# A change to a kernel

A Trainium2 kernel in raw Bass. Each change is traced through the code before it is run; then its result is given, and at the end why.

## The inputs

From the reference program:

~~~python
D_MODEL = 1024
BATCH = 1
SEQ = 512
DEPTH = 2
MEM_LEN = 256
Q_BLOCK = 128
MAX_GROUPS = 8
N_BRANCHES = 4
BRANCH_WIDTH = 256
MLA_HEADS = 4
MLA_NOPE = 64
MLA_ROPE = 32
MLA_V = 64
MLA_Q_RANK = 384
MLA_KV_RANK = 256
ROPE_THETA = 10000.0
SB_HEADS = 4
SB_HEAD_DIM = 64
FOX_HEADS = 4
FOX_HEAD_DIM = 64
MEM_HEADS = 4
MEM_HEAD_DIM = 64
MERGE_RANK = 128
RMS_EPS = 1e-6
LN_EPS = 1e-5
DEEPNORM_ALPHA = (2 * DEPTH) ** 0.25
DEEPNORM_BETA = (8 * DEPTH) ** -0.25
IN_SPLITS = (
    MLA_Q_RANK,
    MLA_KV_RANK,
    MLA_ROPE,
    3 * SB_HEADS * SB_HEAD_DIM,
    3 * FOX_HEADS * FOX_HEAD_DIM,
    FOX_HEADS,
    MEM_HEADS * MEM_HEAD_DIM,
    N_BRANCHES * BRANCH_WIDTH,
    MERGE_RANK,
)
IN_WIDTH = sum(IN_SPLITS)
HEAD_DIM = 64
GRID_W = 64
NQ_A = 4
NKV_A = 2
NQ_B = 4
NKV_B = 2
NH_C = 4
NQ_D = 4
NKV_D = 2
DIFF_DIM = HEAD_DIM // 2
BRANCH_W = 4 * HEAD_DIM
D_MIX = 4 * BRANCH_W
WINDOW = 128
NA_KH = 8
NA_KW = 16
EPS = 1e-6
NEG_INF = -1e30
_drawn_inputs = setup_inputs
def setup_inputs(seed=0):
    out = dict(first_inputs(seed))
    for name, value in second_inputs(seed + 1).items():
        if name != "x":
            out[name + "_2"] = value
    return out
def setup_inputs(seed=0):
    import zlib
    import numpy as np
    out = dict(_drawn_inputs(seed))
    spreads = {}
    factors = {'mem': 5.462,
     'mla_q_norm': 8.0,
     'mla_w_qb': 4.766,
     'mla_kv_norm': 8.0,
     'mla_w_kvb': 3.329,
     'fox_forget_bias': 3.524,
     'w_mem_kv': 5.187,
     'norm_g_2': 4.154,
     'qn_a_2': 8.0,
     'kn_a_2': 8.0,
     'sink_b_2': 8.0,
     'rpb_c_2': 8.0,
     'lam_q2_2': 4.734,
     'lam_k2_2': 8.0,
     'subln_d_2': 8.0,
     'final_g_2': 2.779}
    for name, (base, spread) in spreads.items():
        noise = np.random.default_rng([zlib.crc32(name.encode()), seed]).standard_normal(out[name].shape)
        drawn = base * np.exp(spread * noise) if base else spread * noise
        out[name] = __import__('jax').numpy.asarray(drawn.astype(out[name].dtype))
    for name, factor in factors.items():
        out[name] = (out[name] * factor).astype(out[name].dtype)
    return out
~~~

## The kernel

This version passes the check below. Parts that the changes do not touch are left out, as marked.

~~~python
from contextlib import ExitStack
import numpy as np
import concourse.bass as bass
import concourse.mybir as mybir
F32 = mybir.dt.float32
F32R = mybir.dt.float32r
I32 = mybir.dt.int32
ALU = mybir.AluOpType
ACT = mybir.ActivationFunctionType
AXX = mybir.AxisListType.X
P = 128
S = 512
D = 1024
# ... lines 14 to 18 left out
CONST_COLS = {}
# ... lines 20 to 91 left out
        self.sem, self.n, self.todo, self.seen, self.serial = sem, 0, [], {}, False
    def wait(self, tokens):
        for t in tokens:
            if t is None:
                continue
            if isinstance(t, (list,)):
                self.wait(t)
                continue
            sem, value = t
            if self.seen.get(id(sem), 0) < value:
                self.seen[id(sem)] = value
                self.todo.append(("w", sem, value))
    def op(self, fn, *after, inc=True):
        self.wait(after)
        if self.serial and self.n:
            self.wait([(self.sem, self.n)])
        if inc:
            self.n += 1
        self.todo.append(("i", fn, self.sem if inc else None))
        return (self.sem, self.n) if inc else None
    def dma(self, out, in_, sem, *after, slow=False):
        self.wait(after)
        sem[1] += 16
        s = sem[0]
        self.todo.append(("i", lambda e: e.dma_start(out, in_, allow_slow_non_contiguous=slow).then_inc(s, 16), None))
        return (s, sem[1])
# ... lines 118 to 127 left out
        self.ap, self.free, self.busy = ap, [], False
# ... lines 129 to 131 left out
    def take(self):
        for _ in self.bufs:
            b = self.bufs[self.i % len(self.bufs)]
            self.i += 1
            if not b.busy:
                break
        assert not b.busy
        b.busy = True
        was, b.free = b.free, []
        return b, was
    @staticmethod
    def give(b, *tokens):
        b.busy = False
        b.free = list(tokens)
# ... lines 146 to 149 left out
def build(nc, ctx, a, out):
    def sb(name, shape, dt=F32):
        return ctx.enter_context(nc.sbuf_tensor(name, shape, dt))
    def semaphore(name):
        return ctx.enter_context(nc.semaphore(name))
    PE, DV, AC, PL, SP = (Queue(semaphore(f"s_{n}")) for n in ("pe", "dve", "act", "pool", "sp"))
    PL.serial = True
    nsem = [0]
    def dsem():
        nsem[0] += 1
        return [semaphore(f"d{nsem[0]}"), 0]
    cst = sb("cst", [P, CONSTS.shape[1]])
    xh, xl = sb("xh", [P, 8, S], F32R), sb("xl", [P, 8, S], F32R)
    yh, yl = sb("yh", [P, 8, S], F32R), sb("yl", [P, 8, S], F32R)
    wr = sb("wr", [P, 2, 2048])
    wh, wl = sb("wh", [P, 2, 2048], F32R), sb("wl", [P, 2, 2048], F32R)
    setA = sb("setA", [P, 5120])
    setB = sb("setB", [P, 4096])
# ... lines 168 to 170 left out
    tmpz, nwt = sb("tmpz", [P, S]), sb("nwt", [P, S])
    tbias = sb("tbias", [P, 2, 896])
    tabs = sb("tabs", [P, 2, S])
    par = sb("par", [P, 96])
    small = sb("small", [P, 24, 4])
    fwh, fwl = sb("fwh", [P, 8, 36], F32R), sb("fwl", [P, 8, 36], F32R)
    banks = [ctx.enter_context(nc.psum_tensor(f"pb{i}", [P, S], F32)) for i in range(8)]
    def C(name, p0=0, p1=P):
        lo, hi = CONST_COLS[name]
        return cst[p0:p1, lo:hi]
# ... lines 181 to 184 left out
    SC = Ring([b[:, :] for b in banks[2:5]])
    TR = Ring([b[:, :] for b in banks[5:7]])
    OB = Ring([b[:, :] for b in banks[7:8]])
    TM = Ring([tmp[:, i, :] for i in range(3)])
    TA = Ring([tmp[:, i, :] for i in range(3, 6)])
    ALL = Ring([])
    ALL.bufs = G.bufs + SC.bufs + TR.bufs + OB.bufs
    GR = [ALL]
# ... lines 193 to 195 left out
    U = Ring([u[:, 0, :, :], u[:, 1, :, :]])
# ... lines 197 to 199 left out
        return nc.dram_tensor(name, (S, D), F32, kind="Internal").ap().rearrange("(t p) c -> p t c", p=P)
    def act(out_, in_, f, *after, scale=1.0, bias=None, accum=None):
        b = C("zero", 0, in_.shape[0]) if bias is None else bias
        kw = {} if accum is None else {"accum_out": accum}
        return AC.op(lambda e: e.activation(out_, in_, f, bias=b, scale=scale, **kw), *after)
    def copy(E, out_, in_, *after):
        if E is AC:
            return AC.op(lambda e: e.copy(out_, in_), *after)
        return E.op(lambda e: e.tensor_copy(out_, in_), *after)
    def tt(E, out_, x, y, op, *after):
        return E.op(lambda e: e.tensor_tensor(out_, x, y, op), *after)
    def ts(E, out_, x, s1, s2, op0, op1, *after):
        if op1 is None:
            return E.op(lambda e: e.tensor_scalar(out_, x, s1, None, op0), *after)
        return E.op(lambda e: e.tensor_scalar(out_, x, s1, s2, op0, op1), *after)
    def stt(out_, x, s, y, op0, op1, *after):
        return DV.op(lambda e: e.scalar_tensor_tensor(out_, x, s, y, op0, op1), *after)
    def mm(out_, l, r, start, stop, *after, inc=None, skip=False):
        return PE.op(lambda e: e.matmul(out_, l, r, start=start, stop=stop, skip_group_check=skip), *after,
                     inc=stop if inc is None else inc)
    def trans(out_, in_, n, *after, inc=False):
        return PE.op(lambda e: e.transpose(out_, in_, C("ident", 0, n)), *after, inc=inc)
    d_c = dsem()
    n_head = CONST_COLS["ones"][0]
    t_cst = SP.dma(cst[:, 0:n_head], a["consts"][:, 0:n_head], d_c)
    for q in (PE, DV, AC, PL):
        q.wait([t_cst])
    d_par = dsem()
    with_col = {}
    ncol = [0]
    def param(name, n, src, p0=0, p1=P):
        if name not in with_col:
# ... lines 232 to 271 stand in the diff
        return z
    specs = []
    def wspec(name, kc, cols, pieces):
        specs.append((name, kc, cols, pieces))
    def rows(src):
        return src.rearrange("(k p) c -> p k c", p=P)
    def win(l, c0, c1, name):
        wspec(name, 8, c1 - c0, [((0, 8), (0, c1 - c0), rows(a["w_in"][l][:, c0:c1]))])
    def build_specs():
# ... lines 281 to 304 left out
        for l in range(2):
# ... lines 306 to 317 left out
            for m in range(5):
                c = slice(256 * m, 256 * m + 256) if m < 4 else slice(0, D)
                pieces = []
                for b in (range(3) if m < 4 else (3,)):
# ... lines 322 to 325 left out
                    else:
                        for s in range(2):
# ... lines 328 to 334 stand in the diff
    loaded, halved, used = {}, {}, {}
    def wload():
# ... lines 337 to 340 left out
        name, kc, cols, pieces = specs[j]
        v = wr[:, j % 2, 0:kc * cols].rearrange("p (k c) -> p k c", k=kc)
        for pc in pieces:
            (k0, k1), (c0, c1), src = pc[0:3]
            p0, p1 = pc[3] if len(pc) > 3 else (0, P)
            t = SP.dma(v[p0:p1, k0:k1, c0:c1], src, wsem[j % 2], *(halved[j - 2] if j >= 2 else []))
# ... lines 347 to 353 left out
        name, kc, cols, _ = specs[j]
# ... lines 355 to 358 left out
    def tick():
        if not parts_due:
            return
        j, c0, c1 = parts_due.pop(0)
        r, h_, l_ = (x[:, j % 2, c0:c1] for x in (wr, wh, wl))
        t1 = copy(AC, h_, r, loaded[j], *(used[j - 2] if j >= 2 else []))
        t2 = tt(PL if (c0 // 512) % 2 else DV, l_, r, h_.bitcast(F32), ALU.subtract, t1, loaded[j])
        halved[j] += [t1, t2]
        if not parts_due:
            wload()
    def wnext(name):
        i = st["i"]
        assert specs[i][0] == name, (specs[i][0], name)
        if i == 0:
            wsplit()
        while parts_due:
            tick()
        wsplit()
        st["i"] += 1
        _, kc, cols, _ = specs[i]
        n = kc * cols
        return (i, wh[:, i % 2, 0:n].rearrange("p (k c) -> p k c", k=kc),
                wl[:, i % 2, 0:n].rearrange("p (k c) -> p k c", k=kc), halved[i])
    def wdone(w, t):
        used[w[0]] = [t]
# ... lines 384 to 393 left out
    def drain(g):
        while True:
            try:
                next(g)
            except StopIteration as e:
                return e.value
    def gemm_fm(w, cols, act_h, act_l, ks, after, N=S):
        b, was = GR[0].take()
        M = cols.stop - cols.start
        _, h_, l_, tw = w
        pairs = [(h_[:, k, cols], l_[:, k, cols], act_h[:, k, 0:N], act_l[:, k, 0:N]) for k in ks]
        ps = b.ap[0:M, 0:N]
        t = yield from three(ps, pairs, was, tw, after)
        return b, ps, t
    def gemm_tok(w, tile, cols, act_h, act_l, ks, after, b=None, was=None, off=0):
        _, h_, l_, tw = w
        if b is None:
            b, was = GR[0].take()
        tl = slice(128 * tile, 128 * tile + 128)
        n = cols.stop - cols.start
        ps = b.ap[:, off:off + n]
        pairs = [(act_h[:, k, tl], act_l[:, k, tl], h_[:, k, cols], l_[:, k, cols]) for k in ks]
        t = yield from three(ps, pairs, was, tw, after)
        return b, ps, t
    def split(hout, lout, src, *after, el=None):
        t1 = copy(AC, hout, src, *after)
        t2 = tt(el or DV, lout, src, hout.bitcast(F32), ALU.subtract, t1, *after)
        return [t1, t2]
# ... lines 422 to 428 left out
        t2 = tt(DV, x, rs, rs, ALU.mult, *after)
# ... lines 430 to 432 left out
    def rsqrt_wide(out_, v, dim, after, was):
        t = rsqrt_from(out_, v, 1.0 / dim, "eps6", after, was)
        nb, nwas = TN.take()
        x = nb.ap
        t = tt(DV, x, out_, out_, ALU.mult, t, nwas)
        t = stt(x, v, dim * 1e-6, x, ALU.add, ALU.mult, t)
        t = ts(DV, x, x, -0.5 / dim, 1.5, ALU.mult, ALU.add, t)
        t = tt(DV, out_, out_, x, ALU.mult, t)
        Ring.give(nb, t)
        return t
    def gate(w, ah, al, after):
        ub, was = U.take()
        out_t, held = [], []
# ... lines 446 to 457 left out
        ub.ready = out_t
        wdone(w, (PE.sem, PE.n))
        yield ub
    def run_gen(g):
        last = None
        for x in g:
# ... lines 464 to 470 stand in the diff
            for item in list(later):
                t = item[0].pop(0)()
                if not item[0]:
                    if t is not None:
                        item[1](t)
                    later.remove(item)
# ... lines 477 to 485 left out
        def b_stage(h):
# ... lines 487 to 519 left out
            for n_, (j, s_, a_, b_) in enumerate(plan_):
                end = n_ == len(plan_) - 1
                t = mm(ob.ap[64 * s_:64 * s_ + 64, a_ - 256 * s_:b_ - 256 * s_], vblk(h, j),
                       tb.ap[:, 512 * j + a_:512 * j + b_], s_ not in begun,
# ... lines 524 to 530 stand in the diff
            yield from a_stage(h)
            if prev is not None:
# ... lines 533 to 538 stand in the diff
            W = 128 * (hi - lo)
            sbk, swas = SC.take()
# ... lines 541 to 652 left out
    y_free = []
    ydone = []
# ... lines 655 to 659 left out
        GR[0] = G
        n = m = r = 0
        for _ in main:
# ... lines 663 to 668 left out
        GR[0] = ALL
        for _ in fill:
# ... lines 671 to 675 left out
    def to_features(tile, ntile, ntoks, dh, dl, after, gain=None):
# ... lines 677 to 696 left out
        for half in range(2):
# ... lines 698 to 708 left out
    def advance(gens):
        for g in reversed(gens):
            next(g, None)
# ... lines 712 to 723 left out
        t2 = rsqrt_from(rs, ag[:, 1:2], 1.0, "eps5", t)
        yield
        t2 = newton(rs, ag[:, 1:2], 1.0, 1e-5, s[:, 27:29], t2)
# ... lines 727 to 735 left out
    def rms(i, src_t, gain, t_gain, dst, keep):
# ... lines 737 to 739 left out
        t = act(prob[:, 0, 0:1024], x, ACT.Square, src_t[i], (AC.sem, AC.n), accum=ss)
        t = ts(DV, ms, ss, 1.0 / D, None, ALU.mult, None, t)
        t2 = rsqrt_from(rs, ms, 1.0, "eps6", t)
        yield
        t2 = newton(rs, ms, 1.0, 1e-6, s[:, 33:35], t2)
        keep[i] = stt(dst, x, rs, gain, ALU.mult, ALU.mult, t2, t_gain)
        yield
    d_sp, d_c2 = dsem(), dsem()
# ... lines 748 to 753 stand in the diff
    for i in range(4):
        for _ in tile_features(i, xres[:, i, :], xh, xl, t_xload[i]):
            pass
    t_xs, t_new = list(t_new), []
    PR.bufs[1].free = PT.bufs[0].free = [(PE.sem, PE.n)]
# ... lines 759 to 763 left out
    d_mkv = dsem()
    t_mkv = []
    def project_mem():
# ... lines 767 to 771 left out
        PR.bufs[0].free = [(PE.sem, PE.n)]
        for l in (1, 0):
            for n in range(2):
# ... lines 775 to 781 left out
                for c in range(2):
                    if n == 0:
                        b, ps, t = drain(gemm_fm(w, slice(128 * c, 128 * c + 128), yh, yl, range(8), t_ms, N=256))
# ... lines 785 to 800 left out
    y_free = []
    qA = setA[:, 0:2048].rearrange("p (c s) -> p c s", c=4)
    kA = setA[:, 2048:4096].rearrange("p (c s) -> p c s", c=4)
# ... lines 804 to 809 left out
    def proj_fm(w, dst, scale, xt, free, ready, tz=None):
# ... lines 811 to 827 left out
    def proj_tok(w, dst, xt, free, ready):
# ... lines 829 to 834 left out
        wdone(w, (PE.sem, PE.n))
    def rope(src, n, rot, ct, st_, dst, after, free, tab_t, scale=None):
        b, was = GR[0].take()
        t = mm(b.ap[0:n, :], C(rot, 0, n)[:, 0:n], src, True, True, was, after)
        tb, twas = TM.take()
        t = tt(DV, tb.ap[0:n, :], b.ap[0:n, :], st_, ALU.mult, t, twas, tab_t)
        Ring.give(b, t)
        t2 = tt(DV, src, src, ct, ALU.mult, after, tab_t, t)
        outs = []
        for d, p0 in dst:
# ... lines 845 to 850 left out
    d_res = dsem()
    d_st = dsem()
    t_store = None
    mrh, mrl = sb("mrh", [P, S], F32R), sb("mrl", [P, S], F32R)
    d_fw, d_z = dsem(), dsem()
    fw_free = []
    freeA, freeB = [], []
    t_xready = t_xs
# ... lines 859 to 875 stand in the diff
        magic = float(1.5 * 2 ** 23)
        for shift in (1 << 22, 1 << 11, 1):
            per = TWO_PI * shift
            parts, rest = [], per
# ... lines 880 to 891 left out
        t1 = act(sin1, ang, ACT.Sin, t)
        t2 = act(red, ang, ACT.Sin, t, scale=0.5)
# ... lines 894 to 899 stand in the diff
            t = ts(DV, lam[:, l:l + 1], lam[:, l:l + 1], -1.0, -li, ALU.mult, ALU.add, t)
# ... lines 901 to 907 stand in the diff
        rB = []
        w = wnext("mq")
        for _ in proj_fm(w, qB, 0.125, t_xready, freeB, rB):
# ... lines 911 to 919 stand in the diff
        rB += t_mkv
# ... lines 921 to 925 left out
        att = attention(range(4), mem_range, sa, lambda h, j: mv[:, j, 64 * h:64 * h + 64],
                        out_gated(6, u3, lambda h: (h // 2, h % 2)), rB)
# ... lines 928 to 996 stand in the diff
                b, was = GR[0].take()
                def vcols(v, k):
                    return v[:, k, :].rearrange("p (h r c) -> p h r c", h=4, r=2)[:, :, 1, :]
                tl = slice(128 * i, 128 * i + 128)
# ... lines 1001 to 1006 left out
            wdone(w, (PE.sem, PE.n))
            box["yfree"] = (PE.sem, PE.n)
# ... lines 1009 to 1013 left out
        freeB = [(PE.sem, PE.n)] + box["ok"]
# ... lines 1015 to 1021 left out
        y_free = y_free + [box["yfree"]]
# ... lines 1023 to 1029 left out
        box = {}
        def gate_into(name):
            for x in gate(wnext(name), xh, xl, t_xready):
# ... lines 1033 to 1043 stand in the diff
        ucur = box["u"]
        sa = stick_a(lambda h, i: qB[:, h // 2, 128 * i:128 * i + 128],
                     lambda h, lo, hi: kB[:, h, 128 * lo:128 * hi], rB)
        att = attention(range(4), causal, sa, lambda h, j: vB[:, j, 64 * h:64 * h + 64],
                        out_gated(2, box["u"], lambda h: (h // 2, h % 2)), rB)
        rA = []
# ... lines 1050 to 1063 stand in the diff
                      was, th, t2, t_xready)
            fw_free[:] = [t]
            (zb, w1), (eb, w2) = TM.take(), TM.take()
            z, e_ = zb.ap[0:36, :], eb.ap[0:36, :]
            tz = ts(DV, z, ps, pcol(f"fb{l}", 0, 0, 36), None, ALU.add, None, t, w1)
# ... lines 1069 to 1092 left out
        freeB = [(PE.sem, PE.n)]
# ... lines 1094 to 1101 left out
        def merge_r():
# ... lines 1103 to 1107 left out
            wdone(w, (PE.sem, PE.n))
            yield
        macc = setB[:, :].rearrange("p (m s) -> p m s", m=8)
        t_macc = {}
        def merge_term(m, n, w, k0, cols, yt, first):
# ... lines 1113 to 1121 left out
            t2 = yield from three(b.ap[:, :], [(h_[:, k0 + k, cols], l_[:, k0 + k, cols], yh[:, 2 * n + k, :],
                                                yl[:, 2 * n + k, :]) for k in range(2)], was, tw, yt)
            dst = macc[:, m, :] if first else sg
# ... lines 1125 to 1131 stand in the diff
        def merge_most(yt):
            for m in range(8):
# ... lines 1134 to 1137 left out
                wdone(w, (PE.sem, PE.n))
# ... lines 1139 to 1141 left out
        freeA = [(PE.sem, PE.n)]
# ... lines 1143 to 1154 left out
        for m in range(8):
            if m % 4 == 0:
                w = wnext("mgb")
            drain(merge_term(m, 2, w, 0, slice(128 * (m % 4), 128 * (m % 4) + 128), ydone, False))
# ... lines 1159 to 1164 left out
        y_free = [(PE.sem, PE.n)]
        ydone = []
# ... lines 1167 to 1199 left out
        t_xready = list(t_new)
        for b in PR.bufs + PT.bufs:
            b.free = [(PE.sem, PE.n), t_store, *xn.values(), (AC.sem, AC.n)]
        freeA = [(PE.sem, PE.n), (DV.sem, DV.n), (PL.sem, PL.n)]
        freeB = [(PE.sem, PE.n)]
    rot = {"A": ("rot16", 0), "B": ("rot32", 2), "D": ("rot16", 4)}
    d_tab, d_t = dsem(), [dsem(), dsem()]
    tab_free = [(DV.sem, DV.n)]
    tb_free = [[(PE.sem, PE.n)], [(PE.sem, PE.n)]]
    zraw_free = []
# ... lines 1210 to 1213 left out
    def project(br, qd, kd, vd, free, ready, box, l):
# ... lines 1215 to 1219 left out
        if pair:
            tt_ = load_tabs(br)
            tkz = zeros(kd, free)
        w = wnext(br + "q")
        if not pair:
            yield from proj_fm(w, qd, 0.125, t_xready, free, ready)
# ... lines 1226 to 1263 stand in the diff
        Ring.give(b, t)
        b, was = GR[0].take()
# ... lines 1266 to 1272 left out
    def views(reg, br):
        q = reg[:, 0:1024].rearrange("p (c s) -> p c s", c=2)
        nk, nv = {"A": (2, 128), "B": (2, 128), "C": (4, 256), "D": (4, 128)}[br]
# ... lines 1276 to 1287 stand in the diff
                t_acc[i] = tt(DV, dst, dst, ps, ALU.add, t, tx)
                Ring.give(b, t_acc[i])
                yield
            wdone(w, (PE.sem, PE.n))
    def window(i):
        return (max(0, i - 1), min(4, i + 2))
    def dense(i):
# ... lines 1295 to 1300 stand in the diff
        for _ in project("A", q, k, v, freeA, ready, box, l):
            pass
        for n, (br, reg, _) in enumerate(plan):
            ub, rd = box["u"], list(ready)
            if n < 3:
                nbr, nreg, _ = plan[n + 1]
                ready, box = [], {}
                nq, nk, nv = views(nreg, nbr)
                fill = project(nbr, nq, nk, nv, [(PE.sem, PE.n)], ready, box, l)
            else:
# ... lines 1311 to 1316 stand in the diff
                    mf = lambda h, i, lo, hi: (None, None)
                    sink = None
                else:
                    mf = lambda h, i, lo, hi: (mask_cols("window", 128 * (lo - i + 1), 128 * (hi - i + 1)), None)
                    sink = lambda h, l=l: pcol(f"sink{l}", h)
                sa = softmax_a(lambda h, i, q=q: q[:, h % 2, 128 * i:128 * i + 128],
                               lambda h, lo, hi, k=k: k[:, h // 2, 128 * lo:128 * hi],
                               kr, mf, rd, sink=sink)
# ... lines 1325 to 1351 stand in the diff
                att = attention(c_heads(), dense, sa, lambda h, j, v=v: v[:, j, 64 * h:64 * h + 64],
                                out_gated(4, ub, lambda h: (h // 2, h % 2)), rd)
            else:
                sa = diff_a(lambda h, i, c, q=q: q[:, h % 2, 128 * i:128 * i + 128],
                            lambda h, c, k=k: k[:, 2 * (h // 2) + c, :], l, rd)
                def out_diff(h, ob, t):
# ... lines 1358 to 1363 left out
                    if s == 0:
# ... lines 1365 to 1383 stand in the diff
        used_all = (PE.sem, PE.n)
        t_g = AC.dma(grow, bcast(a["norm_g_2"], 1, D) if l == 0 else bcast(a["final_g_2"].unsqueeze(0), 0, D), d_res,
# ... lines 1386 to 1392 stand in the diff
                yield from rms(i, xf, grow, t_g, setB[:, D * i:D * i + D], xn)
# ... lines 1394 to 1396 left out
        stored, late = {}, []
# ... lines 1398 to 1404 stand in the diff
            late.append(last_tile(i))
            advance(late)
        wdone(w, (PE.sem, PE.n))
        y_free = [(PE.sem, PE.n)]
        ydone = []
# ... lines 1410 to 1416 left out
        if l == 0:
# ... lines 1418 to 1421 left out
            for b in PR.bufs + PT.bufs:
                b.free = [(PE.sem, PE.n), t_store, (DV.sem, DV.n), (AC.sem, AC.n)]
        else:
            SP.wait([stored[3]])
# ... lines 1426 to 1441 left out
def bcast(src, l, n, p=P):
    row = src[l:l + 1, 0:n]
    return bass.AP(row.tensor, row.offset, [[0, p], [1, n]])
# ... lines 1445 to 1465 left out
~~~

## The check

Each version is built for the chip and then run in the instruction-level simulator with its race detector on. The run must end, and the outputs must be finite and agree with the reference within bounds. A version can fail by a data race, a semaphore race, a deadlock, NaN or inf, wrong values, a read of memory that it has not written, or a refusal by the build. The simulator fills memory that was never written with NaN and refuses most reads of bytes that still belong to an earlier tile.

## Change 1, to the kernel above

~~~diff
--- before.py
+++ after.py
@@ -232,40 +232,18 @@
             with_col[name] = (ncol[0], n)
             ncol[0] += n
         c0 = with_col[name][0]
-        return AC.dma(par[p0:p1, c0:c0 + n], src, d_par, slow=True)
+        return SP.dma(par[p0:p1, c0:c0 + n], src, d_par, slow=True)
     def pcol(name, k=0, p0=0, p1=P, n=1):
         c0 = with_col[name][0] + k
         return par[p0:p1, c0:c0 + n]
-    t_pz = DV.op(lambda e: e.memset(par[:, :], 0.0))
-    AC.wait([t_pz])
-    for l in range(2):
-        param(f"qn{l}", 3, a["mla_q_norm"][l].rearrange("(k p) -> p k", p=P))
-        param(f"kvn{l}", 2, a["mla_kv_norm"][l].rearrange("(k p) -> p k", p=P))
-        for p0 in (0, 32):
-            param(f"fb{l}", 1, a["fox_forget_bias"][l].rearrange("(p o) -> p o", o=1), p0, p0 + 4)
-        for p0 in (0, 64):
-            param(f"qna{l}", 1, a["qn_a_2"][l].rearrange("(p o) -> p o", o=1), p0, p0 + 64)
-            param(f"kna{l}", 1, a["kn_a_2"][l].rearrange("(p o) -> p o", o=1), p0, p0 + 64)
-            param(f"sub{l}", 1, a["subln_d_2"][l].rearrange("(p o) -> p o", o=1), p0, p0 + 64)
-        t_par = param(f"sink{l}", 4, bcast(a["sink_b_2"], l, 4))
-    lamt = setA[:, 2816:3072].rearrange("p (l f c) -> p l f c", l=2, f=4)
-    d_lam = dsem()
-    for l in range(2):
-        for f, nm in enumerate(("lam_q1_2", "lam_k1_2", "lam_q2_2", "lam_k2_2")):
-            t_lam = AC.dma(lamt[:, l, f, :], bcast(a[nm], l, 32), d_lam)
     lam, sub, qna8 = sb("lam", [P, 2]), sb("sub", [P, 2]), sb("qna8", [P, 2])
     ls = sb("ls", [P, 8])
-    pi = setA[0:96, 0:512].bitcast(I32)
-    d_pos = dsem()
-    t_pos = AC.dma(pi, bcast(a["positions"], 0, S, 96), d_pos)
     def tables_of(name):
         AC.todo.append(("i", lambda e: e.preload_act_table_set(name), None))
     zrow = setA[0:60, 2560:2816].rearrange("p (l c) -> p l c", l=2)
     zscr = nc.dram_tensor("zscr", (2, 60, 64, P), F32, kind="Internal").ap()
     d_zi, d_zo = dsem(), dsem()
-    t = PL.op(lambda e: e.memset(zrow[:, :, :], 0.0))
-    for l in range(2):
-        ti = AC.dma(zrow[:, l, 48:79], a["rpb_c_2"][l].rearrange("h r c -> (h r) c"), d_zi, t)
+    t_zr = PL.op(lambda e: e.memset(zrow[:, :, :], 0.0))
     def spread_bias():
         for l in range(2):
             z = AC.dma(zscr[l], zrow[:, l, :].unsqueeze(1).to_broadcast([60, 64, P]), d_zo, ti)
@@ -328,7 +306,7 @@
                             pieces.append(((k0, k0 + 2), (0, n),
                                            blk[128 * s:128 * s + 128, :].rearrange("(k p) c -> p k c", p=64),
                                            (64 * s, 64 * s + 64)))
-                wspec("wo2", *((6, 256) if m < 4 else (2, D)), pieces)
+                wspec("wo2a" if m < 4 else "wo2b", *((6, 256) if m < 4 else (2, D)), pieces)
     build_specs()
     wsem = [dsem(), dsem()]
     st = {"i": 0, "split": 0, "load": 0}
@@ -464,7 +442,7 @@
             if x is not None:
                 last = x
         return last
-    def attention(heads, keyrange, stage_a, vblk, emit_out, qkv_ready):
+    def attention(heads, keyrange, stage_a, vblk, emit_out, qkv_ready, closing=None):
         pend = {}
         later = []
         def advance():
@@ -524,7 +502,9 @@
                        not any(q_[1] == s_ for q_ in plan_[n_ + 1:]), pt_t[j], owas, qkv_ready, skip=True, inc=end)
                 begun.add(s_)
             Ring.give(tb, t)
-            emit_out(h, ob, t)
+            rest = emit_out(h, ob, t)
+            if rest:
+                later.append((rest, lambda t: None))
             yield
         prev = None
         for h in heads:
@@ -533,6 +513,10 @@
                 yield from b_stage(prev)
             prev = h
         yield from b_stage(prev)
+        if closing:
+            closing()
+        while later:
+            advance()
     def softmax_a(qf, kf, keyrange, maskf, ready, extra=None, sink=None, scale=1.0):
         def f(h, i, dst, was):
             lo, hi = keyrange(i)
@@ -748,6 +732,28 @@
     t_xload = [SP.dma(xres[:, i, :], a["x"][0][128 * i:128 * i + 128, :], dsem()) for i in range(4)]
     wload()
     wload()
+    pi = setA[0:96, 0:512].bitcast(I32)
+    d_pos = dsem()
+    t_pos = SP.dma(pi, bcast(a["positions"], 0, S, 96), d_pos)
+    t_pz = DV.op(lambda e: e.memset(par[:, :], 0.0))
+    SP.wait([t_pz])
+    for l in range(2):
+        param(f"qn{l}", 3, a["mla_q_norm"][l].rearrange("(k p) -> p k", p=P))
+        param(f"kvn{l}", 2, a["mla_kv_norm"][l].rearrange("(k p) -> p k", p=P))
+        for p0 in (0, 32):
+            param(f"fb{l}", 1, a["fox_forget_bias"][l].rearrange("(p o) -> p o", o=1), p0, p0 + 4)
+        for p0 in (0, 64):
+            param(f"qna{l}", 1, a["qn_a_2"][l].rearrange("(p o) -> p o", o=1), p0, p0 + 64)
+            param(f"kna{l}", 1, a["kn_a_2"][l].rearrange("(p o) -> p o", o=1), p0, p0 + 64)
+            param(f"sub{l}", 1, a["subln_d_2"][l].rearrange("(p o) -> p o", o=1), p0, p0 + 64)
+        t_par = param(f"sink{l}", 4, bcast(a["sink_b_2"], l, 4))
+    lamt = setA[:, 2816:3072].rearrange("p (l f c) -> p l f c", l=2, f=4)
+    d_lam = dsem()
+    for l in range(2):
+        for f, nm in enumerate(("lam_q1_2", "lam_k1_2", "lam_q2_2", "lam_k2_2")):
+            t_lam = SP.dma(lamt[:, l, f, :], bcast(a[nm], l, 32), d_lam)
+    for l in range(2):
+        ti = SP.dma(zrow[:, l, 48:79], a["rpb_c_2"][l].rearrange("h r c -> (h r) c"), d_zi, t_zr)
     t_tail = SP.dma(cst[:, n_head:], a["consts"][:, n_head:], d_c2)
     memt = prob[:, 0, :].rearrange("p (t c) -> p t c", t=2)
     t_m = SP.dma(memt, a["mem"][0].rearrange("(t p) c -> p t c", p=P), d_sp)
@@ -859,17 +865,6 @@
     grow = setA[:, 4 * D:5 * D]
     cos1, sin1 = tabs[0:96, 0, :], tabs[0:96, 1, :]
     def first_tables():
-        for q in (DV, AC, PL):
-            q.wait([t_par])
-        lam_last = []
-        for l in range(2):
-            li = 0.8 - 0.6 * float(np.exp(-0.3 * l))
-            for f in range(2):
-                t = tt(DV, lamt[:, l, 2 * f, :], lamt[:, l, 2 * f, :], lamt[:, l, 2 * f + 1, :], ALU.mult, t_lam)
-                t = DV.op(lambda e, l=l, f=f: e.tensor_reduce(ls[:, 2 * l + f:2 * l + f + 1], lamt[:, l, 2 * f, :],
-                                                              AXX, ALU.add), t)
-            lam_last.append((l, li, t))
-        t_lamred = t
         pos, ang, kk, red = (setA[0:96, 512 * i:512 * (i + 1)] for i in (1, 2, 3, 4))
         t = copy(DV, pos, pi, t_pos)
         t = ts(DV, ang, pos, C("invf", 0, 96), None, ALU.mult, None, t)
@@ -894,6 +889,19 @@
         t = tt(DV, red, red, red, ALU.mult, t2)
         t_rope = ts(DV, cos1, red, -2.0, 1.0, ALU.mult, ALU.add, t, t1)
         tables_of("natural_log_exp_and_others")
+        return t_rope
+    def lambdas():
+        for q in (DV, AC, PL):
+            q.wait([t_par])
+        lam_last = []
+        for l in range(2):
+            li = 0.8 - 0.6 * float(np.exp(-0.3 * l))
+            for f in range(2):
+                t = tt(DV, lamt[:, l, 2 * f, :], lamt[:, l, 2 * f, :], lamt[:, l, 2 * f + 1, :], ALU.mult, t_lam)
+                t = DV.op(lambda e, l=l, f=f: e.tensor_reduce(ls[:, 2 * l + f:2 * l + f + 1], lamt[:, l, 2 * f, :],
+                                                              AXX, ALU.add), t)
+            lam_last.append((l, li, t))
+        t_lamred = t
         t = act(ls[:, 0:4], ls[:, 0:4], ACT.Exp, t_lamred)
         for l, li, _ in lam_last:
             t = tt(DV, lam[:, l:l + 1], ls[:, 2 * l:2 * l + 1], ls[:, 2 * l + 1:2 * l + 2], ALU.subtract, t)
@@ -901,7 +909,8 @@
             t = ts(DV, sub[:, l:l + 1], pcol(f"sub{l}"), 1.0 - li, None, ALU.mult, None, t)
             t = ts(DV, qna8[:, l:l + 1], pcol(f"qna{l}"), 0.125, None, ALU.mult, None, t)
         t_lamdone = t
-        return t_rope, t_lamred, t_lamdone
+        return t_lamdone
+    rope1 = first_tables()
     for l in range(2):
         if l == 0:
             t_z = spread_bias()
@@ -911,9 +920,9 @@
             pass
         u3 = run_gen(gate(wnext("g3"), xh, xl, t_xready))
         if l == 0:
-            rope1, t_lamred, t_lamdone = first_tables()
+            project_mem()
+            t_lamdone = lambdas()
             freeA += [rope1, t_z]
-            project_mem()
             y_free = [(PE.sem, PE.n)]
             for q in (PE, DV, PL):
                 q.wait([t_tail])
@@ -928,69 +937,90 @@
         rA = []
         box = {}
         def mla_proj():
-            srcs = [("cq0", 0), ("cq0", 128), ("cq1", 0), ("cq1", 128), ("ckr", 0)]
-            cur = None
-            raws = []
-            for n, (nm, c0) in enumerate(srcs):
-                if cur is None or cur[0] != nm:
-                    cur = (nm, wnext(nm))
-                b, ps, t = yield from gemm_fm(cur[1], slice(c0, c0 + 128), xh, xl, range(8), t_xready)
-                raw = (setB[:, 1024 + 512 * n:1536 + 512 * n] if n < 3 else
-                       setA[:, 512 * (n - 3):512 * (n - 3) + 512])
-                t = copy(DV, raw, ps, t, freeB if n < 3 else freeA)
+            nh, nl = yh, yl
+            raws, sq = [], []
+            def take_tile(w, c0):
+                b, ps, t = yield from gemm_fm(w, slice(c0, c0 + 128), xh, xl, range(8), t_xready)
+                n = len(raws)
+                raw = setB[:, 1024 + 512 * n:1536 + 512 * n]
+                t = copy(DV, raw, ps, t, freeB)
                 Ring.give(b, t)
-                raws.append((raw, t))
-                if nm != "ckr" and c0 == 128:
-                    wdone(cur[1], (PE.sem, PE.n))
+                raws.append(raw)
+                tb, twas = TM.take()
+                sq.append((tb, act(tb.ap, raw, ACT.Square, t, twas)))
                 yield
-            b, ps, t = yield from gemm_fm(cur[1], slice(64, 160), xh, xl, range(8), t_xready)
-            kp = setA[0:96, 1024:1536]
-            t_kp = copy(AC, kp, ps, t, freeA)
-            Ring.give(b, t_kp)
-            wdone(cur[1], (PE.sem, PE.n))
-            yield
-            nh, nl = yh, yl
-            ok = []
-            for grp, gname, dim in (((0, 1, 2), f"qn{l}", 384), ((3, 4), f"kvn{l}", 256)):
+            def normed(grp, gname, dim):
                 b, was = GR[0].take()
-                tls = []
                 for n in grp:
-                    tb, twas = TM.take()
-                    t = act(tb.ap, raws[n][0], ACT.Square, raws[n][1], twas)
+                    tb, t = sq[n]
                     t = mm(b.ap[:, :], C("ones"), tb.ap, n == grp[0], n == grp[-1], t, was, inc=True)
                     Ring.give(tb, t)
                 tb, twas = TM.take()
                 t = rsqrt_wide(tb.ap, b.ap, dim, t, twas)
                 Ring.give(b, t)
+                ok = []
                 for n in grp:
-                    r = raws[n][0]
+                    r = raws[n]
                     t2 = stt(r, r, pcol(gname, n - grp[0]), tb.ap, ALU.mult, ALU.mult, t)
-                    tl = split(nh[:, n, :], nl[:, n, :], r, t2, y_free, el=PL)
-                    ok += tl
+                    ok += split(nh[:, n, :], nl[:, n, :], r, t2, y_free, el=PL)
                 Ring.give(tb, t2)
-                yield
-            box["ok"] = list(ok)
-            outs = rope(kp, 96, "rot16", cos1, sin1, [(kA[64:96, h, :], 64) for h in range(4)], t_kp, freeA, rope1)
-            rA.extend(outs)
+                return ok
+            w = wnext("cq0")
+            yield from take_tile(w, 0)
+            yield from take_tile(w, 128)
+            wdone(w, (PE.sem, PE.n))
+            w = wnext("cq1")
+            yield from take_tile(w, 0)
+            b, ps, t3 = yield from gemm_fm(w, slice(128, 256), xh, xl, range(8), t_xready)
+            wdone(w, (PE.sem, PE.n))
+            okq = normed((0, 1, 2), f"qn{l}", 384)
+            raw = setB[:, 2560:3072]
+            t = copy(DV, raw, ps, t3, freeB)
+            Ring.give(b, t)
+            raws.append(raw)
+            tb, twas = TM.take()
+            sq.append((tb, act(tb.ap, raw, ACT.Square, t, twas)))
+            yield
+            w = wnext("ckr")
+            yield from take_tile(w, 0)
+            b, ps, t = yield from gemm_fm(w, slice(64, 160), xh, xl, range(8), t_xready)
+            kp = setB[0:96, 3584:4096]
+            t_kp = copy(AC, kp, ps, t, freeB)
+            Ring.give(b, t_kp)
+            wdone(w, (PE.sem, PE.n))
+            okv = normed((3, 4), f"kvn{l}", 256)
             yield
             w = wnext("qb")
-            for h in range(4):
-                b, ps, t = yield from gemm_fm(w, slice(96 * h, 96 * h + 96), nh, nl, range(3), ok)
-                tb, twas = TM.take()
-                q = tb.ap[0:96, :]
-                t = copy(DV, q, ps, t, twas)
-                Ring.give(b, t)
-                outs = rope(q, 96, "rot16", cos1, sin1, [(qA[0:96, h, :], 0)], t, ok + [t_kp] + outs, rope1)
-                Ring.give(tb, *outs)
+            held = None
+            outs = []
+            for h in range(5):
+                if h < 4:
+                    b, ps, t = yield from gemm_fm(w, slice(96 * h, 96 * h + 96), nh, nl, range(3), okq)
+                    tb, twas = TM.take()
+                    t = copy(DV, tb.ap[0:96, :], ps, t, twas)
+                    Ring.give(b, t)
+                    tick()
+                if h == 0:
+                    outs = rope(kp, 96, "rot16", cos1, sin1, [(kA[64:96, j, :], 64) for j in range(4)], t_kp, freeA,
+                                rope1)
+                else:
+                    hb, ht = held
+                    outs = rope(hb.ap[0:96, :], 96, "rot16", cos1, sin1, [(qA[0:96, h - 1, :], 0)], ht, freeA, rope1)
+                    Ring.give(hb, *outs)
                 rA.extend(outs)
+                if h == 0:
+                    box["ok"] = okq + okv + outs
+                held = (tb, t)
                 yield
             wdone(w, (PE.sem, PE.n))
             w = wnext("kvb")
+            ok = okv
             for h in range(4):
                 b, ps, t = yield from gemm_fm(w, slice(128 * h, 128 * h + 64), nh[:, 3:5, :], nl[:, 3:5, :], range(2), ok)
                 t = copy(AC, kA[0:64, h, :], ps, t, freeA)
                 Ring.give(b, t)
                 rA.append(t)
+                tick()
                 yield
             _, wh_, wl_, tw = w
             for i in range(4):
@@ -1033,11 +1063,26 @@
                 if x is not None:
                     box["u"] = x
                 yield
+        fox_w = []
+        def fox_weights():
+            tb, twas = TM.take()
+            foxw = tb.ap[:, 0:288].rearrange("p (k c) -> p k c", k=8)
+            tz = DV.op(lambda e: e.memset(tb.ap[:, 0:288], 0.0), twas)
+            for p0 in (0, 32):
+                t = SP.dma(foxw[:, :, p0:p0 + 4], rows(a["w_in"][l][:, 2208:2212]), d_fw, tz, slow=True)
+            for _ in range(4):
+                yield
+            th = copy(AC, fwh[:, :, :], foxw, t, tz, fw_free)
+            t2 = tt(DV, fwl[:, :, :], foxw, fwh[:, :, :].bitcast(F32), ALU.subtract, th, t)
+            Ring.give(tb, th, t2)
+            fox_w.extend([th, t2])
+            yield
         def lazily(name, f, *args):
             yield from f(wnext(name), *args)
         interleave(att, chain(lazily("sbq", proj_fm, qB, 0.125, t_xready, freeB, rB),
                               lazily("sbk", proj_fm, kB, None, t_xready, freeB, rB),
                               lazily("sbv", proj_tok, vB, t_xready, freeB, rB),
+                              fox_weights(),
                               gate_into("g1")), SH["mla"])
         freeA = [(PE.sem, PE.n)]
         Ring.give(ucur, (DV.sem, DV.n))
@@ -1050,14 +1095,7 @@
         box = {}
         def fox_gates():
             box["z"] = [zeros(qA, freeA), zeros(kA, freeA)]
-            tb, twas = TM.take()
-            foxw = tb.ap[:, 0:288].rearrange("p (k c) -> p k c", k=8)
-            tz = DV.op(lambda e: e.memset(tb.ap[:, 0:288], 0.0), twas)
-            for p0 in (0, 32):
-                t = SP.dma(foxw[:, :, p0:p0 + 4], rows(a["w_in"][l][:, 2208:2212]), d_fw, tz, slow=True)
-            th = copy(AC, fwh[:, :, :], foxw, t, tz, fw_free)
-            t2 = tt(DV, fwl[:, :, :], foxw, fwh[:, :, :].bitcast(F32), ALU.subtract, th, t)
-            Ring.give(tb, th, t2)
+            th, t2 = fox_w
             b, was = GR[0].take()
             ps = b.ap[0:36, :]
             t = yield from three(ps, [(fwh[:, k, :], fwl[:, k, :], xh[:, k, :], xl[:, k, :]) for k in range(8)],
@@ -1125,7 +1163,8 @@
             t = stt(dst, sg, 1.0, b.ap, ALU.add, ALU.mult, t, t2, freeB if first else None)
             Ring.give(b, t)
             if not first:
-                t = tt(PL, macc[:, m, :], macc[:, m, :], sg, ALU.add, t, t_macc[m])
+                E = DV if n == 2 and m % 2 else PL
+                t = tt(E, macc[:, m, :], macc[:, m, :], sg, ALU.add, t, t_macc[m])
             Ring.give(tb, t)
             t_macc[m] = t
             tick()
@@ -1226,38 +1265,59 @@
             yield from proj_fm(wnext("Ck"), kd, None, t_xready, free, ready)
             yield from proj_tok(wnext("Cv"), vd, t_xready, free, ready)
             return
-        qscale = {"A": 1.0, "B": 0.125, "D": float(32 ** -0.5)}[br]
-        for n in range(3):
-            if n == 2:
-                wdone(w, (PE.sem, PE.n))
-                w = wnext(br + "kv")
-                b, ps, t = yield from gemm_fm(w, slice(0, 128), xh, xl, range(8), t_xready)
-            else:
-                b, ps, t = yield from gemm_fm(w, slice(128 * n, 128 * n + 128), xh, xl, range(8), t_xready)
-            tb, twas = TM.take()
+        qscale = {"A": None, "B": 0.125, "D": float(32 ** -0.5)}[br]
+        sides = []
+        def beside(g):
+            while True:
+                try:
+                    next(g)
+                except StopIteration as e:
+                    return e.value
+                for x in list(sides):
+                    if next(x, x) is x:
+                        sides.remove(x)
+                yield
+        def behind(n, tb, t, sqb, tsq):
             raw = tb.ap
-            t = ts(DV, raw, ps, 1.0 if n == 2 else qscale, None, ALU.mult, None, t, twas)
-            Ring.give(b, t)
-            if br == "A":
-                sb_, swas = TM.take()
-                t1 = act(sb_.ap, raw, ACT.Square, t, swas)
-                b, was = GR[0].take()
-                t1 = mm(b.ap, C("bones"), sb_.ap, True, True, t1, was)
-                t1 = rsqrt_wide(sb_.ap, b.ap, 64, t1, None)
-                Ring.give(b, t1)
-                g = pcol(f"kna{l}") if n == 2 else qna8[:, l:l + 1]
-                t = stt(raw, raw, g, sb_.ap, ALU.mult, ALU.mult, t1, t, t_lamdone)
-                Ring.give(sb_, t)
             if n == 2:
                 z = 128 // kd.shape[1]
                 dst = [(kd[z * r:z * r + z, r, :], z * r) for r in range(kd.shape[1])]
             else:
                 dst = [(qd[:, n, :], 0)]
-            ready.extend(rope(raw, P, rot[br][0], tabs[:, 0, :], tabs[:, 1, :], dst, t, [free, tkz], tt_))
-            Ring.give(tb, ready[-1])
-            tab_free[:] = [ready[-1]]
+            if br != "A":
+                outs = rope(raw, P, rot[br][0], tabs[:, 0, :], tabs[:, 1, :], dst, t, [free, tkz], tt_)
+            else:
+                t2, = rope(raw, P, rot[br][0], tabs[:, 0, :], tabs[:, 1, :], [(raw, 0)], t, None, tt_)
+                b, was = GR[0].take()
+                t1 = mm(b.ap, C("bones"), sqb.ap, True, True, tsq, was)
+                t1 = rsqrt_wide(sqb.ap, b.ap, 64, t1, None)
+                Ring.give(b, t1)
+                outs = [tt(DV, d, raw[p0:p0 + d.shape[0], :], sqb.ap[p0:p0 + d.shape[0], :], ALU.mult, t1, t2, free,
+                           tkz) for d, p0 in dst]
+                Ring.give(sqb, outs[-1])
+            ready.extend(outs)
+            Ring.give(tb, outs[-1])
+            tab_free[:] = [outs[-1]]
             yield
-        b, ps, t = yield from gemm_fm(w, slice(128, 256), xh, xl, range(8), t_xready)
+        for n in range(3):
+            if n == 2:
+                wdone(w, (PE.sem, PE.n))
+                w = wnext(br + "kv")
+            c0 = 128 * (n % 2)
+            b, ps, t0 = yield from beside(gemm_fm(w, slice(c0, c0 + 128), xh, xl, range(8), t_xready))
+            tb, twas = TM.take()
+            sqb = tsq = None
+            g = 1.0 if n == 2 else qscale
+            if br == "A":
+                g = pcol(f"kna{l}") if n == 2 else qna8[:, l:l + 1]
+            t = ts(DV, tb.ap, ps, g, None, ALU.mult, None, t0, twas, t_lamdone)
+            if br == "A":
+                sqb, swas = TM.take()
+                tsq = act(sqb.ap, ps, ACT.Square, t, t0, swas)
+            Ring.give(b, t, tsq)
+            sides.append(behind(n, tb, t, sqb, tsq))
+            yield
+        b, ps, t = yield from beside(gemm_fm(w, slice(128, 256), xh, xl, range(8), t_xready))
         wdone(w, (PE.sem, PE.n))
         tb, twas = TM.take()
         t = copy(AC, tb.ap, ps, t, twas)
@@ -1276,12 +1336,23 @@
         v0 = 1024 + 512 * nk
         return (q, reg[:, 1024:v0].rearrange("p (c s) -> p c s", c=nk),
                 reg[:, v0:v0 + 4 * nv].rearrange("p (t c) -> p t c", t=4))
+    def wo2_part(w, i, m, k, yt, b=None):
+        _, h_, l_, tw = w
+        was = None
+        if b is None:
+            b, was = ALL.take()
+        tl, c = slice(128 * i, 128 * i + 128), slice(512 * m, 512 * m + 512)
+        ya, yb = yh[:, 6 + k, tl], yl[:, 6 + k, tl]
+        mm(b.ap, ya, h_[:, k, c], k == 0, False, was, tw, yt)
+        mm(b.ap, ya, l_[:, k, c], False, False)
+        t = mm(b.ap, yb, h_[:, k, c], False, k == 1)
+        return b, t
     xacc = setA[:, 0:4 * D].rearrange("p (t c) -> p t c", t=4)
     t_acc = {}
     def out_partial(yt, free):
         tx = AC.dma(xacc, x_scr[-1], d_res, free, t_store)
         for m in range(4):
-            w = wnext("wo2")
+            w = wnext("wo2a")
             for i in range(4):
                 b, ps, t = yield from gemm_tok(w, i, slice(0, 256), yh, yl, range(6), yt)
                 dst = xacc[:, i, 256 * m:256 * m + 256]
@@ -1295,6 +1366,15 @@
         return (0, 4)
     for l in range(2):
         freeA, freeB = [(PE.sem, PE.n), (DV.sem, DV.n)], [(PE.sem, PE.n)]
+        def load_bias(h):
+            base = (l * 60 + h * 15) * 8192 + 63
+            for half in range(2):
+                src = bass.AP(zscr.tensor, base + (1 - half) * 8192, [[127, 64], [8192, 14], [1, 64]])
+                t = SP.dma(tbias[64 * half:64 * half + 64, h % 2, :].rearrange("p (j c) -> p j c", j=14),
+                           src, d_t[h % 2], tb_free[h % 2], t_z)
+            dst = tbias[:, h % 2, :].rearrange("p (j c) -> p j c", j=14)
+            cm = C("cmask").unsqueeze(1).to_broadcast([P, 14, 64])
+            return tt(PL, dst, dst, cm, ALU.add, t)
         plan = [("A", setA, freeA), ("B", setB, freeB), ("C", setA, None), ("D", setB, None)]
         ready, box = [], {}
         q, k, v = views(setA, "A")
@@ -1311,6 +1391,8 @@
                 fill = out_partial(list(ydone), [(PE.sem, PE.n)])
             def place_pair(h):
                 return (h % 2, h // 2)
+            if br == "B":
+                bias_ready = {h: load_bias(h) for h in range(2)}
             if br in "AB":
                 kr = dense if br == "A" else window
                 if br == "A":
@@ -1325,27 +1407,14 @@
                 att = attention(range(4), kr, sa, lambda h, j, v=v: v[:, j, 64 * (h // 2):64 * (h // 2) + 64],
                                 out_gated(2 * n, ub, place_pair), rd)
             elif br == "C":
-                tloaded = {}
-                def bias_of(h):
-                    if h not in tloaded:
-                        base = (l * 60 + h * 15) * 8192 + 63
-                        for half in range(2):
-                            src = bass.AP(zscr.tensor, base + (1 - half) * 8192, [[127, 64], [8192, 14], [1, 64]])
-                            t = SP.dma(tbias[64 * half:64 * half + 64, h % 2, :].rearrange("p (j c) -> p j c", j=14),
-                                       src, d_t[h % 2], tb_free[h % 2], t_z)
-                        dst = tbias[:, h % 2, :].rearrange("p (j c) -> p j c", j=14)
-                        cm = C("cmask").unsqueeze(1).to_broadcast([P, 14, 64])
-                        tloaded[h] = tt(PL, dst, dst, cm, ALU.add, t)
-                    return tloaded[h]
                 def mf(h, i, lo, hi):
-                    t = bias_of(h)
-                    if i == 3 and h < 3:
-                        tb_free[(h + 1) % 2] = tb_free[(h + 1) % 2]
-                    return tbias[:, h % 2, 64 * (6 - 2 * i):64 * (6 - 2 * i) + 512], t
+                    return tbias[:, h % 2, 64 * (6 - 2 * i):64 * (6 - 2 * i) + 512], bias_ready[h]
                 def c_heads():
                     for h in range(4):
                         yield h
-                        tb_free[h % 2] = [(DV.sem, DV.n)]
+                        if h < 2:
+                            tb_free[h] = [(DV.sem, DV.n)]
+                            bias_ready[h + 2] = load_bias(h + 2)
                 sa = softmax_a(lambda h, i, q=q: q[:, h // 2, 128 * i:128 * i + 128],
                                lambda h, lo, hi, k=k: k[:, h, :],
                                dense, mf, rd)
@@ -1365,19 +1434,31 @@
                         return
                     tb, twas = TA.take()
                     t1 = act(tb.ap, tmpz[:, :], ACT.Square, t, twas)
-                    b, was = GR[0].take()
-                    t1 = mm(b.ap, C("bones"), tb.ap, True, True, t1, was)
-                    t1 = rsqrt_wide(tb.ap, b.ap, 64, t1, None)
-                    Ring.give(b, t1)
-                    t1 = stt(tmpz[:, :], tmpz[:, :], sub[:, l:l + 1], tb.ap, ALU.mult, ALU.mult, t1)
-                    t1 = tt(DV, tmpz[:, :], tmpz[:, :], ub.ap[:, c, :], ALU.mult, t1, ub.ready)
-                    Ring.give(tb, t1)
-                    tl = split(yh[:, 6 + c, :], yl[:, 6 + c, :], tmpz[:, :], t1, y_free)
-                    zraw_free[:] = tl
-                    ydone.extend(tl)
+                    def scaled():
+                        b, was = GR[0].take()
+                        t = mm(b.ap, C("bones"), tb.ap, True, True, t1, was)
+                        t = rsqrt_wide(tb.ap, b.ap, 64, t, None)
+                        Ring.give(b, t)
+                        t = stt(tmpz[:, :], tmpz[:, :], sub[:, l:l + 1], tb.ap, ALU.mult, ALU.mult, t)
+                        t = tt(DV, tmpz[:, :], tmpz[:, :], ub.ap[:, c, :], ALU.mult, t, ub.ready)
+                        Ring.give(tb, t)
+                        tl = split(yh[:, 6 + c, :], yl[:, 6 + c, :], tmpz[:, :], t, y_free)
+                        zraw_free[:] = tl
+                        y_last[c] = tl
+                    return [lambda: None, scaled]
+                y_last = {}
+                first = {}
+                def closing():
+                    first["w"] = wnext("wo2b")
+                    GR[0] = ALL
+                    for i in range(3):
+                        for m in range(2):
+                            first[i, m] = wo2_part(first["w"], i, m, 0, y_last[0])
                 att = attention((0, 2, 1, 3), dense, sa, lambda h, j, v=v: v[:, j, 64 * (h // 2):64 * (h // 2) + 64],
-                                out_diff, rd)
+                                out_diff, rd, closing)
             interleave(att, fill, SH[br])
+            if br == "C":
+                tb_free = [[(DV.sem, DV.n)], [(DV.sem, DV.n)]]
             Ring.give(ub, (DV.sem, DV.n))
             if n < 3:
                 q, k, v = nq, nk, nv
@@ -1386,7 +1467,7 @@
                      used_all)
         xn, xf, t_new = {}, {}, []
         scr = scratch("x3") if l == 0 else out[0].rearrange("(t p) c -> p t c", p=P)
-        w = wnext("wo2")
+        w = first["w"]
         def last_tile(i):
             if l == 0:
                 stored[i] = SP.dma(scr[:, i, :], xres[:, i, :], d_st, xf[i])
@@ -1398,7 +1479,9 @@
         for i in range(4):
             for m in range(2):
                 c = slice(512 * m, 512 * m + 512)
-                b, ps, t = drain(gemm_tok(w, i, c, yh[:, 6:8, :], yl[:, 6:8, :], range(2), ydone))
+                b, t = first.get((i, m)) or wo2_part(w, i, m, 0, y_last[0])
+                b, t = wo2_part(w, i, m, 1, y_last[1], b)
+                ps = b.ap
                 t = tt(DV, xres[:, i, c], xacc[:, i, c], ps, ALU.add, t, used_all, t_acc[i])
                 Ring.give(b, t)
             xf[i] = t
~~~

### Trace

1. The diff, hunk by hunk.
- `param`, `pi`, `lamt` and `zrow` loads move from AC to SP, after two `wload()` calls. Semaphores `d_par`, `d_pos`, `d_lam`, `d_zi`; tokens `t_pz`, `t_zr`.
- `wo2` becomes `wo2a` and `wo2b`.
- `attention` gains `closing`, deferred `rest` steps and a drain of `later`.
- `first_tables` is split; `rope1` comes before the loop, `lambdas()` after `project_mem()`.
- `mla_proj`: five raws and `kp` in `setB`, squares held in TM, q ropes one head late, extra `tick()`.
- `fox_weights` moves to the "mla" interleave; `fox_w` list, `fwh`, `fwl`, `d_fw`.
- `merge_term`: the `macc` add runs on DV for n == 2 and odd m.
- `project`: `beside`, `behind`, `sides`; the A norm is applied after the rope.
- `wo2_part`, `load_bias`, `bias_ready`, `tb_free`, `d_t`.
- `out_diff` defers `scaled`; `y_last`, `first`; `closing` takes six PSUM banks.

2. Moved loads. `SP.wait([t_pz])` orders the `par` memset before the `param` DMAs. `t_par` is the last token of `d_par`: 9 DMAs per layer after the first two, 2+2+6+1 = 11 per layer, 22 in all, value 352, the full count. `t_lam` is 8 × 16 = 128, and `ti` is 32 behind `t_zr`; both are full counts. `spread_bias` is called at l == 0, after `ti` is bound. The regions are disjoint: `pi` is `setA` 0:512, tables 512:2560, `zrow` 2560:2816, `lamt` 2816:3072.

3. `lambdas()`. DV, AC and PL wait for `t_par` before the MLA reads of `pcol`. Are the `lamt` reads covered before `setA` is overwritten? `freeA += [rope1, t_z]` no longer implies them, since `rope1` is now an earlier DV token. `lamt` lies inside `kA` (2048:4096, head 1 is 2560:3072). On partitions 64:96 the writer is the `kp` rope; its engine is in the left-out lines 845 to 850. The chain in `lambdas` waits on DV's own semaphore through `t_lamdone`, so any later DV token covers the reduces. The AC copy into `kA[0:64, h, :]` follows a matmul waiting on `okv`, built on later DV tokens, which closes that side.

4. `mla_proj` layout. n = 0..4 gives `setB` 1024:1536, 1536:2048, 2048:2560, 2560:3072 (written by hand) and 3072:3584; `kp` is 3584:4096. `len(raws)` is 4 at the `ckr` tile, so the index is right. Whether the concurrent memory attention reads `setB` above 2560 rests on left-out views of `mk` and `mv`.

5. TM ring in `mla_proj` (3 buffers). Squares 0, 1, 2 hold all three. `normed((0,1,2))` gives all back, takes one for the rsqrt and returns it. Squares 3 and 4 hold two; `normed((3,4))` frees them. In the head loop at h = 1: held buffer of head 0, new buffer of head 1, and the rope's temporary make three, which fits. At h = 4 no gemm runs, `held` is head 3, and it is roped into `qA[0:96, 3, :]` and returned. PSUM: the `cq1` second bank stays taken while `normed` takes another from G, two banks, with no yield between. The ring counts fit as long as attention uses TA, which is in left-out lines.

6. `fox_w`. It is set by `fox_w = []` at the indentation of the layer loop body, so each layer gets a new list, and `fox_w.extend([th, t2])` leaves exactly two items for `th, t2 = fox_w`. `d_fw` reaches 32 for layer 0 and 64 for layer 1; `tz` of layer 1 comes long after. `fw_free` still guards the rewrite of `fwh`. One TM buffer is held over four yields; the attention alongside may also use TM only in unseen lines.

7. `merge_term`. The add waits on `t` and `t_macc[m]`, whichever engine produced them. Both inputs are SBUF from partition 0, legal on DV.

8. `project`, the `sides` list. `behind(n)` is a generator, run only when `beside` advances. Side 0 runs at the first yield of gemm 1, side 1 in gemm 2, side 2 in the v gemm, provided `three` yields at least once; it is left out. All of `behind` runs at its first `next`. TM for A: raw and square hold two, the rope takes a third and must return it inside `rope`; `rsqrt_wide` uses TN. Both are freed before the next raw is taken.

9. PSUM in `project`. DV reads `ps` in `ts`, then `act(sqb.ap, ps, ACT.Square, t, t0, swas)` waits on `t`, so the two engines never touch the bank together, which the Trainium skill, "PSUM — Partial Sum Buffer", requires even for two reads. `Ring.give(b, t, tsq)` covers both. `None` tokens are skipped by `wait`.

10. Values for A. Old: rope(raw·g·r). New: rope(ps·g)·r, with r from the unscaled `ps`. r is per column and per 64-partition head; `rot16` mixes partitions inside a head, so the scale commutes. The in-place rope with destination `(raw, 0)` yields one token for `t2,`. The final `tt` has both inputs at the same `p0`.

11. `load_bias`. At B, heads 0 and 1 load: `d_t[0]` and `d_t[1]` each reach 32. After head 0's stage A ends, `tb_free[0] = (DV.sem, DV.n)` and head 2 loads, 64; the old code used the same token point. Are head 0's mask reads all issued by then? Deferred steps in `later` could remain; `a_stage` is left out. Layer 1 loads wait on `tb_free` reset after C, a later DV count, so those are ordered.

12. Deferred `scaled`. Heads run 0, 2, 1, 3. `out_diff` returns `[lambda: None, scaled]` on the second head of a pair; `scaled` needs two `advance()` calls. The next head writes `tmpz` after waiting on `zraw_free`, which `scaled` sets. If `a_stage` calls `advance` at least twice between consecutive `b_stage` calls, `scaled` for pair 0 runs first; it has four query tiles, but the call sites are left out. `closing` reads `y_last[0]` after two further stages. `scaled` returns None, so `item[1]` is skipped. `c` is bound per call. The other `emit_out` return value is unseen; a truthy token there would break `later`.

13. `closing` and banks. It takes six of the eight in ALL. `ob` of the last head must be returned in left-out lines; then `scaled` takes a seventh from `GR[0] = ALL`. `wnext("wo2b")` asserts that all four `wo2a` were taken, so `fill` must be exhausted before attention ends; this depends on `SH["D"]`, left out. `used` for the last `wo2a` depends on the same thing.

14. `wo2_part`. k = 0: start on the first matmul, `stop` false, no increment, t is None; the tuple is still truthy for `first.get`. k = 1 waits on `y_last[1]` and stops on the third matmul, with an increment. Each group owns a whole bank, N = 512, so no foreign start clears its bits. Tile 3 takes two more banks after earlier ones are given back. `yh[:, 6]` is covered by `y_last[0]`; `ydone` is no longer needed.

15. Weighing. No printed line shows a certain fault. The open points are the order of `fill` against `closing` (a build assert), the `advance` count before `tmpz` is rewritten, and `setB` 2560:4096 against the memory attention. The riskiest printed access is the ScalarE square of `ps`, closed by its wait on `t`. The forecast is a pass, with moderate confidence.

Verdict before the run: it passes the check (chance of passing: 62 in 100).

### Result

The version passed the check.

## Why change 1 passed

A near version failed with a data race:

~~~text
PsumBankConflict: PSUM bank conflict (core 0): Activation READ(pb0) and the earlier DVE READ(pb0) both use PSUM bank 0, partitions 0-31, and nothing orders them: the earlier instruction is DVE instruction #1327 and engine Activation is only synchronized with DVE instructions through #1323.
[cut]
~~~

From that version to this one:

~~~diff
--- before.py
+++ after.py
@@ -1308,11 +1308,11 @@
             tb, twas = TM.take()
             sqb = tsq = None
+            g = 1.0 if n == 2 else qscale
+            if br == "A":
+                g = pcol(f"kna{l}") if n == 2 else qna8[:, l:l + 1]
+            t = ts(DV, tb.ap, ps, g, None, ALU.mult, None, t0, twas, t_lamdone)
             if br == "A":
                 sqb, swas = TM.take()
-                tsq = act(sqb.ap, ps, ACT.Square, t0, swas)
-                g = pcol(f"kna{l}") if n == 2 else qna8[:, l:l + 1]
-            else:
-                g = 1.0 if n == 2 else qscale
-            t = ts(DV, tb.ap, ps, g, None, ALU.mult, None, t0, twas, t_lamdone)
+                tsq = act(sqb.ap, ps, ACT.Square, t, t0, swas)
             Ring.give(b, t, tsq)
             sides.append(behind(n, tb, t, sqb, tsq))
~~~

The easiest place to break is in `project` for branch A. The change makes two engines read the same PSUM tile `ps`: VectorE in `ts(DV, tb.ap, ps, g, ...)` and ScalarE in the Square. The earlier kernel had one reader of that bank, because it squared the SBUF copy: `act(sb_.ap, raw, ACT.Square, t, swas)`.

The rule comes from the Trainium skill, "PSUM — Partial Sum Buffer": two engines on one bank and quadrant at once collide, reads against reads included, and colliding reads return wrong data. The message agrees.

`tsq = act(sqb.ap, ps, ACT.Square, t, t0, swas)` closes it: `t` is the token of the `ts`, so ScalarE starts after VectorE has finished. `Ring.give(b, t, tsq)` holds the bank until both are done.

The near version had `act(sqb.ap, ps, ACT.Square, t0, swas)`, written in the code before the `ts`. Both waited for the matmul token `t0` and neither for the other. The message reports Activation READ(pb0) against DVE READ(pb0), DVE instruction #1327, with Activation synchronized only through #1323. It names no source lines; #1327 is likely that `ts`, since the diff alters only this pair. Neither version was run on a chip.

The trace in hindsight. The forecast was right. Step 9 decided it, quoting the wait on `t`; step 15 named that access as the riskiest. Step 2's "9 DMAs per layer after the first two" is awkward but right: there are 11 per layer, so 9 follow the first two; 22 and 352 stand. Step 13 overstates one inference: the assert in `wnext("wo2b")` needs only that `fill` has taken its fourth `wo2a`, not that `fill` is exhausted, since `out_partial` still has tiles to run after that `wnext`. Steps 3, 4, 5, 6, 8, 11, 12 and 13 rested on left-out lines. The pass settles, for the simulator, `fill` taking its last `wo2a` before `closing`, `scaled` running before `tmpz` is rewritten, and `setB` 2560:4096 against the memory attention.

To carry over. When a change moves a ScalarE or VectorE read from an SBUF copy onto the PSUM tile itself, list every reader of that bank and quadrant and check, for two on different engines, that something orders them, such as one waiting on the other's token or on a later token of that engine; for such a pair, both waiting on the same matmul is not enough.
